# A change to a kernel

A Trainium2 kernel in raw Bass. Each change is traced through the code before it is run; then its result is given, and at the end why.

## The inputs

From the reference program:

~~~python
D_MODEL = 1024
BATCH = 1
SEQ = 256
DEPTH = 2
D_MLSTM = D_MODEL
N_MLSTM_HEADS = 4
MLSTM_HEAD_DIM = D_MLSTM // N_MLSTM_HEADS
D_CONV = D_MODEL
N_CONV_GROUPS = 8
D_MIX = D_MLSTM + D_CONV
D_IN_PROJ = 2 * D_MLSTM + 2 * D_CONV
MLSTM_CONV_K = 4
CONFORMER_CONV_K = 31
CHUNK = 128
D_FF = 4 * D_MODEL
N_ADA = 6
EPS = 1e-6
DEPTH_2 = 1
MEM_LEN = 256
RMS_EPS = 1e-6
NEG_INF = -1e30
FORCE = 1e6
POOL_WINDOWS = (2, 4, 8, 16)
POOL_GROUPS = len(POOL_WINDOWS)
POOL_GROUP_DIM = D_MODEL // 8
POOL_WIDTH = POOL_GROUPS * POOL_GROUP_DIM
NSA_HEADS = 16
NSA_KV_HEADS = 4
NSA_GROUP = NSA_HEADS // NSA_KV_HEADS
HEAD_DIM = 64
NSA_WIDTH = NSA_HEADS * HEAD_DIM
KV_WIDTH = NSA_KV_HEADS * HEAD_DIM
CMP_LEN = 32
CMP_STRIDE = 16
SEL_BLOCK = 64
N_SELECT = 16
WINDOW = 512
NSA_Q_BLOCK = 64
X_HEADS = 4
X_HEAD_DIM = 128
X_WIDTH = X_HEADS * X_HEAD_DIM
N_BUCKETS = 32
MAX_DISTANCE = 128
PEER_HEADS = 8
N_KEYS = 128
N_EXPERTS = N_KEYS * N_KEYS
PEER_QDIM = 256
PEER_HALF = PEER_QDIM // 2
def setup_inputs(seed=0):
    out = dict(first_inputs(seed))
    for name, value in second_inputs(seed + 1).items():
        if name != "x":
            out[name + "_2"] = value
    return out
def setup_inputs(seed=0):
    import zlib
    import numpy as np
    out = dict(_drawn_inputs(seed))
    spreads = {}
    factors = {'b_conv_m': 5.224,
     'g_mh': 3.716,
     'b_dw': 3.966,
     'g_cn': 2.967,
     'b_cn': 8.0,
     'pe_k_2': 64.0,
     'g_mem_2': 8.0,
     'g_ffn_2': 5.874,
     'rel_bias_2': 3.061,
     'pool_scale_2': 3.895}
    for name, (base, spread) in spreads.items():
        noise = np.random.default_rng([zlib.crc32(name.encode()), seed]).standard_normal(out[name].shape)
        drawn = base * np.exp(spread * noise) if base else spread * noise
        out[name] = __import__('jax').numpy.asarray(drawn.astype(out[name].dtype))
    for name, factor in factors.items():
        out[name] = (out[name] * factor).astype(out[name].dtype)
    return out
~~~

## The kernel

This version passes the check below. Parts that the changes do not touch are left out, as marked.

~~~python
from contextlib import ExitStack
import concourse.bass as bass
from concourse import mybir
ALU = mybir.AluOpType
ACT = mybir.ActivationFunctionType
AX = mybir.AxisListType
F32 = mybir.dt.float32
U32 = mybir.dt.uint32
P = 128
T = 256
D = 1024
CT = D // P
DEPTH = 2
H = 4
DH = 256
# ... lines 16 to 30 stand in the diff
NPC = 400
NH, G, R, HD = 16, 4, 4, 64
# ... lines 33 to 38 left out
PH, TOPK = 8, 16
# ... lines 40 to 64 left out
def second_weight(a, name):
    w_in = a["w_in_2"][0].rearrange("(k p) n -> p k n", p=P)
# ... lines 67 to 102 left out
def build_program(nc, a, out):
    ctx = ExitStack()
    with ctx:
        def sb(name, shape, dt=F32):
            return ctx.enter_context(nc.sbuf_tensor(name, shape, dt))
        ring = sb("ring", [P, RING, SLOT])
        xT = sb("xT", [P, CT, T])
        hT = sb("hT", [P, CT, T])
        tmp = sb("tmp", [P, CT, T])
        region = sb("region", [P, 32768])
        at = 0
# ... lines 114 to 117 left out
        U = cut(8192).rearrange("p (c t) -> p c t", t=T)
        xc = cut(2048).rearrange("p (c t) -> p c t", t=T)
# ... lines 120 to 123 left out
        ada_in = cut(4096).rearrange("p (b k n) -> p b k n", b=2, k=CT)
        ada_acc = cut(6144)
# ... lines 126 to 150 left out
        bias = [piece(26624, 2048).rearrange("p (h t) -> p h t", h=NH), piece(28672, 4096).rearrange("p (h t) -> p h t", h=NH)]
# ... lines 152 to 156 left out
        acc = piece(8192, 2048).rearrange("p (s d) -> p s d", s=2)
# ... lines 158 to 165 left out
        y = hT
        prow = qT.rearrange("p c t -> p (c t)")[:, 0:DEPTH * 4 * P].rearrange("p (l k q) -> p l k q", l=DEPTH, k=4)
        small = sb("small", [P, 3584])
# ... lines 169 to 176 stand in the diff
        ident = sb("ident", [P, P])
        ones = sb("ones", [P, P])
        eps_col = sb("eps_col", [P, 1])
        causal = sb("causal", [P, 2, T])
        wpg = small_piece(1504, 512).rearrange("p (g d) -> p g d", g=4)
        pick = small_piece(2048, 1024, CT).rearrange("p (h q) -> p h q", h=CT)
        rstd = sb("rstd", [P, T])
        gates = small_piece(3328, 256, 2 * H)
        vrow = small_piece(0, 256, CT)
        to_row = sb("to_row", [P, CT, CT])
# ... lines 187 to 229 left out
        ms = [ctx.enter_context(nc.psum_tensor(f"ms{i}", [P, 2, T], F32)) for i in range(2)]
        sems = {}
        def sem(name):
            if name not in sems:
                sems[name] = ctx.enter_context(nc.semaphore(name))
            return sems[name]
# ... lines 236 to 262 left out
        def _(sp):
            def load_params(l):
                r = prow[:, l]
                for dst, n, src in (
                    (B_ADA, 48, a["b_ada"]), (G_PRE_MIX, 8, a["g_pre_mix"]), (G_PRE_MLP, 8, a["g_pre_mlp"]),
                    (G_POST_MIX, 8, a["g_post_mix"]), (G_POST_MLP, 8, a["g_post_mlp"]), (B_CONV_M, 8, a["b_conv_m"]),
                    (G_MH, 8, a["g_mh"]), (B_DW, 8, a["b_dw"]), (G_CN, 8, a["g_cn"]), (B_CN, 8, a["b_cn"]),
                ):
                    sp.dma_start(r[dst:dst + n, 0, :], src[l].rearrange("(r q) -> r q", q=P)).then_inc(sem("params_in"), 16)
                wdw = a["w_dw"][l].rearrange("k (c q) -> (k c) q", q=P)
                sp.dma_start(r[:, 1, :], wdw[0:P, :]).then_inc(sem("params_in"), 16)
                sp.dma_start(r[0:120, 2, :], wdw[P:248, :]).then_inc(sem("params_in"), 16)
                sp.dma_start(r[0:32, 3, :], a["w_conv_m"][l].rearrange("k (c q) -> (k c) q", q=P)).then_inc(sem("params_in"), 16)
            sp.dma_start(c_rows, a["c"][0].rearrange("(r q) -> r q", q=P)).then_inc(sem("c_in"), 16)
            sp.dma_start(x_tok, a["x"][0].rearrange("(s p) d -> p s d", p=P)).then_inc(sem("x_in"), 16)
            for l in range(DEPTH):
                load_params(l)
                if l == 0:
                    for j in range(4):
# ... lines 282 to 288 stand in the diff
                    sp.dma_start(wqkv[:, m], w[l].rearrange("h (c p) e -> p (h c) e", p=P)).then_inc(sem("wqkv_in"), 16)
                sp.dma_start(wg[:, :, :], a["w_gates"][l].rearrange("(j p h) g -> p j (h g)", p=P, h=H)).then_inc(sem("wg_in"), 16)
                sp.dma_start(bg[:, :], a["b_gates"][l].rearrange("(g o) -> g o", o=1)).then_inc(sem("wg_in"), 16)
            for lo, n, src in ((G_MIX2, 8, a["g_mix_2"][0]), (G_MEM2, 8, a["g_mem_2"][0]), (G_FFN2, 8, a["g_ffn_2"][0]),
                               (POOL_SC2, 4, a["pool_scale_2"][0])):
                sp.dma_start(prow2[lo:lo + n, :], src.rearrange("(r q) -> r q", q=P)).then_inc(sem("params2_in"), 16)
            for m, src in enumerate((a["pe_k_2"][0], a["pe_v_2"][0])):
                for h in range(2):
                    sp.dma_start(pe_raw[:, m, h, :], src).then_inc(sem("params2_in"), 16)
            for n, (name, l, j) in enumerate(jobs):
                if n >= RING:
                    sp.wait_ge(sem("slot_used"), n - RING + 1)
                dst = ring[:, n % RING, :]
                if name in ("w_in", "w_ff1"):
                    src = a[name][l].rearrange("(k p) n -> p k n", p=P)[:, :, 256 * j:256 * j + 256]
                    dst = dst.rearrange("p (k n) -> p k n", n=256)
                elif name == "w_out":
                    src = a[name][l].rearrange("(k p) n -> p k n", p=P)[:, :, P * j:P * j + P]
                    dst = dst.rearrange("p (k n) -> p k n", n=P)
                elif name in ("q0", "q1", "q2", "q3"):
                    gp, rp = divmod(int(name[1]), 2)
                    w = a["w_in_2"][0].rearrange("(k p) n -> p k n", p=P)
                    dst = dst.rearrange("p (k r h d) -> p k r h d", r=2, h=2, d=HD)
                    for r in range(2):
                        for hf in range(2):
                            c = 512 + 256 * (2 * gp + hf) + P * rp + HD * r
                            sp.dma_start(dst[:, :, r, hf, :], w[:, :, c:c + HD]).then_inc(ring_full[n % RING], 16)
                    continue
                elif l == 2:
                    src = second_weight(a, name)
                    dst = dst.rearrange("p (k n) -> p k n", n=src.shape[2])
                else:
# ... lines 321 to 327 stand in the diff
            for s in range(2):
                sp.wait_ge(sem("out_ready"), s + 1)
                sp.dma_start(out[0, P * s:P * s + P, :], h_tok[:, s, :]).then_inc(sem("out_done"), 16)
            sp.wait_ge(sem("out_done"), 32)
        @block.gpsimd
        def _(pool):
# ... lines 334 to 337 left out
            nc.gpsimd.memset(ones[:, :], 1.0)
# ... lines 339 to 355 left out
            def load(n):
# ... lines 357 to 405 stand in the diff
            pool.dma_start(rel[0:N_BUCKETS, :], a["rel_bias_2"]).then_inc(sem("bias_in"), 16)
            pool.wait_ge(sem("mix_ready"), DEPTH * CT)
# ... lines 408 to 413 left out
            pool.dma_start(bias_dram.rearrange("p h u -> h p u"), bias_w[0:NH, :].unsqueeze(1).broadcast_to([NH, P, 512])).then_inc(sem("bias_out"), 16)
            pool.wait_ge(sem("bias_out"), 16)
            for s in range(2):
                n = P * (s + 1)
                src = bass.AP(tensor=bias_dram.tensor, offset=255 - P * s, ap=[[NH * 512 - 1, P], [512, NH], [1, n]])
                pool.dma_start(bias[s], src).then_inc(sem("toeplitz_in"), 16)
            pool.wait_ge(sem("memT_ready"), 1)
            pool.dma_start(rc, a["rcount"].partition_broadcast(P)).then_inc(sem("rcount_in"), 16)
            pool.wait_ge(sem("x_ready"), 2 * DEPTH * CT)
# ... lines 423 to 425 left out
            total = 2 * PH * TOPK
# ... lines 427 to 438 left out
        def _(pe):
            bank = 0
            emptied = {"proj_drained": 0, "merge_drained": 0}
            emptied_at = []
            def take_bank(by="proj_drained", other=False):
                nonlocal bank
                if bank >= 2 and not other:
                    pe.wait_ge(sem(emptied_at[bank - 2][0]), emptied_at[bank - 2][1])
# ... lines 447 to 471 left out
            pe.wait_ge(sem("params_in"), 16 * 13 * DEPTH)
            pe.wait_ge(sem("std_ready"), 1)
            for l in range(DEPTH):
                b = ms[l][:, :, :].rearrange("p s t -> p (s t)")
                for k, n, c0 in ((0, W_DW, 0), (1, P, W_DW), (2, 120, W_DW + P), (3, 32, W_CONV)):
# ... lines 477 to 485 left out
            pe.wait_ge(sem("params_kept"), 2)
# ... lines 487 to 494 stand in the diff
                    if first_wait is not None and m == 0:
                        pe.wait_ge(sem("h_ready"), first_wait + k + 1)
                    i = nc.tensor.matmul(b[:, m, :], w[:, k, P * m:P * m + P], hT[:, k, :], start=(k == 0), stop=(k == CT - 1))
                if m == 1:
                    i.then_inc(sem("slot_used"), 1)
            def wide(name, l, js, first_wait=None):
                for j in js:
# ... lines 502 to 515 stand in the diff
                pe.wait_ge(sem("proj_drained"), bank)
                for m in (2, 0, 1):
                    if m == 0:
                        pe.wait_ge(sem("xc_ready"), l + 1)
                    for h in range(H):
                        b = take_bank()
                        for e in range(2):
                            for d in range(2):
                                src = U if m == 2 else xc
# ... lines 525 to 527 left out
                    if m == 2:
                        for s in range(2):
                            for hp in range(2):
                                b = take_bank()
                                for h in range(2):
                                    for d in range(2):
                                        c = 2 * (2 * hp + h) + d
                                        i = nc.tensor.matmul(b[:, h, :], U[:, c, P * s:P * s + P], wqkv[:, 2, c, :],
# ... lines 536 to 538 left out
                pe.wait_ge(sem("proj_drained"), bank)
# ... lines 540 to 546 left out
                i.then_inc(sem("gates_made"), 1)
# ... lines 548 to 554 stand in the diff
                i.then_inc(sem("r_turned"), 1)
                for h in range(H):
# ... lines 557 to 563 stand in the diff
                                     rows[:, :, :].rearrange("p a t -> p (a t)"), start=True, stop=True).then_inc(sem("rows_spread"), 1)
# ... lines 565 to 570 left out
                    z = ("w_in", l, 5 + h)
# ... lines 572 to 598 left out
                def out_half(j, b, half):
                    w = ring_slot(("w_out", l, j)).rearrange("p (k n) -> p k n", n=P)
                    for k in range(8 * half, 8 * half + 8):
# ... lines 602 to 605 left out
                        i = nc.tensor.matmul(b[:, 0, :], w[:, k, :], U[:, 8 + k, :], start=(k == 0), stop=(k == 15))
                    if half:
                        i.then_inc(sem("slot_used"), 1)
# ... lines 609 to 616 stand in the diff
                        i.then_inc(sem("gn_summed"), 1)
# ... lines 618 to 620 left out
                    i = nc.tensor.matmul(ms[0][0:CT, 0, :], to_row[:, c, :], tmp[:, c, :], start=(c == 0), stop=(c == CT - 1))
                i.then_inc(sem("var_made"), 1)
                take_bank(other=True)
                begun.append(ms[1])
                out_half(2, begun[2], 0)
                pe.wait_ge(sem("var_inverse"), 2 * l + 2)
                for c in range(CT):
                    i = nc.tensor.matmul(st[:, c, :], pick[:, c, :], vrow, start=True, stop=True)
                    if c % 2:
                        i.then_inc(sem("gn_spread"), 1)
                for j in range(8):
                    if j < len(begun):
                        b = begun[j]
                    else:
# ... lines 635 to 643 stand in the diff
                    if j % 2 == 0:
                        b = take_bank()
                    for k in range(16):
# ... lines 647 to 652 stand in the diff
                        for s in range(2):
# ... lines 654 to 661 left out
            def columns(name, src, h_first=False, by="proj_drained", k_tiles=CT, tiles=(0, 1), last=True):
                w = second_slot(name).rearrange("p (k n) -> p k n", k=k_tiles)
                b = take_bank(by)
                for n, m in enumerate(tiles):
                    for k in range(k_tiles):
                        if h_first and n == 0:
                            pe.wait_ge(sem("h_ready"), 4 * CT + k + 1)
# ... lines 669 to 832 left out
            for j in range(PH):
                w = second_slot(f"peer_q{j}").rearrange("p (k n) -> p k n", k=CT)
                b = take_bank()
                for m in range(2):
                    for k in range(CT):
                        if j == 0 and m == 0:
                            pe.wait_ge(sem("h_ready"), 5 * CT + k + 1)
# ... lines 840 to 845 left out
        def _(act):
            steps = 0
            def link(i):
                nonlocal steps
                steps += 1
                i.then_inc(sem("act_step"), 1)
                act.wait_ge(sem("act_step"), steps)
            norms = 0
            bank = 0
            qkv = 0
            def norm(src, x_at=None):
# ... lines 857 to 866 left out
                nc.scalar.activation(rstd[:, :], ms[0][:, 0, :], ACT.Sqrt, bias=eps_col[:, 0:1], scale=1.0 / D).then_inc(sem("std_ready"), 1)
            act.wait_ge(sem("c_turned"), 1)
            nc.scalar.activation(c_act[:, :], ms[0][:, 0, 0:CT], ACT.Silu).then_inc(sem("c_ready"), 1)
            act.wait_ge(sem("x_turned"), 1)
            nc.scalar.copy(xT[:, :, :], st[:, :, :]).then_inc(sem("x_kept"), 1)
# ... lines 872 to 874 left out
            for l in range(DEPTH):
                act.wait_ge(sem("params_turned"), l + 1)
                b = ms[l][:, :, :].rearrange("p s t -> p (s t)")
                nc.scalar.copy(pc[:, l, :], b[:, 0:NPC]).then_inc(sem("params_kept"), 1)
            act.wait_ge(sem("params2_turned"), 1)
            nc.scalar.copy(pc2[:, :], ms[0][:, 0, 0:28])
            nc.scalar.copy(pe_T[:, :, :].rearrange("p m i -> p (m i)"), ms[0][:, 1, 0:2 * CMP_LEN]).then_inc(sem("params2_kept"), 1)
            act.wait_ge(sem("params2_kept"), 1)
            def drain(dst, func, n=2, job=None, other=None):
                nonlocal bank, qkv
# ... lines 885 to 889 left out
                i = nc.scalar.activation(dst, (other or pj[bank % 2])[:, 0:n, :], func)
                i.then_inc(sem("proj_drained"), 1)
# ... lines 892 to 903 stand in the diff
                nc.scalar.activation(tmp[:, c, :], y[:, c, :], ACT.Square).then_inc(sem("squares"), 1)
            def drain_u(l, js):
                for j in js:
                    drain(U[:, 2 * j:2 * j + 2, :], ACT.Sigmoid if j >= 12 or 4 <= j < 8 else ACT.Copy, job=("w_in", l, j))
# ... lines 908 to 923 stand in the diff
                act.wait_ge(sem("gates_made"), l + 1)
                nc.scalar.activation(gates[:, :], ms[0][0:2 * H, 0, :], ACT.Identity, bias=bg[:, 0:1]).then_inc(sem("gates_kept"), 1)
# ... lines 926 to 930 left out
                nc.scalar.activation(fgr[:, 2, :], fgr[:, 1, :], ACT.Ln, bias=ones[0:H, 0:1]).then_inc(sem("softplus"), 1)
                drain_u(l, [4])
# ... lines 933 to 936 left out
                for h in range(H):
# ... lines 938 to 945 left out
                    if h < 3:
                        drain_u(l, [5 + h])
                for h in range(H):
                    act.wait_ge(sem("hm_centred"), H * l + h + 1)
                    nc.scalar.activation(hT[:, 2 * h:2 * h + 2, :], tmp[:, 2 * h:2 * h + 2, :], ACT.Square).then_inc(sem("hm_squared"), 1)
                act.wait_ge(sem("var_made"), 2 * l + 1)
                nc.scalar.activation(vrow, ms[0][0:CT, 0, :], ACT.Sqrt, bias=eps_col[0:CT, 0:1], scale=1.0 / DH).then_inc(sem("var_std"), 1)
                for b in range(4):
                    act.wait_ge(sem("gn_centred"), 4 * l + b + 1)
                    nc.scalar.activation(tmp[:, 2 * b:2 * b + 2, :], U[:, 16 + 2 * b:18 + 2 * b, :], ACT.Square).then_inc(sem("gn_squared"), 1)
                act.wait_ge(sem("var_made"), 2 * l + 2)
                nc.scalar.activation(vrow, ms[0][0:CT, 0, :], ACT.Sqrt, bias=eps_col[0:CT, 0:1], scale=1.0 / P).then_inc(sem("var_std"), 1)
                for c in range(CT):
                    if c % 2 == 0:
                        act.wait_ge(sem("gn_scaled"), 4 * l + c // 2 + 1)
                    nc.scalar.activation(U[:, 16 + c, :], U[:, 16 + c, :], ACT.Silu, bias=pc[:, l, B_CN + c:B_CN + c + 1],
                                         scale=pc[:, l, G_CN + c:G_CN + c + 1]).then_inc(sem("mix_ready"), 1)
                for c in range(CT):
# ... lines 964 to 970 stand in the diff
                    link(nc.scalar.activation(link_dst, pj[bank % 2][:, :, :], ACT.Relu))
                    nc.scalar.activation(link_dst, link_dst, ACT.Square).then_inc(sem("proj_drained"), 1)
                    bank += 1
                if l == DEPTH - 1:
# ... lines 975 to 977 left out
                    nc.scalar.activation(mstat[:, 1, :], mstat[:, 0, :], ACT.Sqrt, bias=eps_col[:, 0:1], scale=1.0 / D).then_inc(sem("mem_std"), 1)
                for c in range(CT):
                    drain_y(c, ("w_ff2", l, 2 * c + 1))
                if l == DEPTH - 1:
# ... lines 982 to 988 left out
            def drain2(dst, name, func=ACT.Copy, shape=None):
# ... lines 990 to 995 left out
                return nc.scalar.activation(dst, src, func).then_inc(sem("proj_drained"), 1)
# ... lines 997 to 1002 left out
            act.wait_ge(sem("proj_drained"), bank)
            act.sem_inc(sem("cmpT_kept"), 1)
# ... lines 1005 to 1012 left out
            nc.scalar.activation(bgate[:, :, :].rearrange("p s n -> p (s n)"), pj[bank_of()][:, 0, 0:96], ACT.Sigmoid).then_inc(sem("proj_drained"), 1)
# ... lines 1014 to 1025 left out
            act.wait_ge(sem("proj_drained"), bank)
            act.sem_inc(sem("vx_kept"), 1)
            turned = 0
            for u, (g, s) in enumerate(UNITS):
# ... lines 1030 to 1052 left out
                            i.then_inc(sem("proj_drained"), 1)
                            bank += 1
                        act.wait_ge(sem("proj_drained"), bank)
# ... lines 1056 to 1064 left out
                            act.wait_ge(sem("proj_drained"), bank)
# ... lines 1066 to 1070 left out
                        nc.scalar.copy(probsT[:, m, j].rearrange("p r t -> p (r t)"), pj[bank_of()][:, :, :].rearrange("p a t -> p (a t)")).then_inc(sem("proj_drained"), 1)
# ... lines 1072 to 1075 left out
                    nc.scalar.copy(pcmpT[0:nb, :, :].rearrange("p r t -> p (r t)"), pj[bank_of()][0:nb, :, :].rearrange("p a t -> p (a t)")).then_inc(sem("proj_drained"), 1)
                    bank += 1
                act.wait_ge(sem("proj_drained"), bank)
# ... lines 1079 to 1085 left out
                i.then_inc(sem("proj_drained"), 1)
                bank += 1
                act.wait_ge(sem("proj_drained"), bank)
                act.sem_inc(sem("o_kept"), 1)
            act.sem_inc(sem("attention_done"), 1)
# ... lines 1091 to 1095 left out
            for j in range(PH):
# ... lines 1097 to 1099 left out
                act.sem_inc(sem("proj_drained"), 1)
# ... lines 1101 to 1103 left out
                if j < 2:
                    act.wait_ge(sem("tok_turned"), j + 1)
                    nc.scalar.copy((h_tok, acc)[j].rearrange("p s d -> p (s d)"), st[:, :, :].rearrange("p c t -> p (c t)")).then_inc(sem("tok_kept"), 1)
# ... lines 1107 to 1111 left out
            for s in range(2):
                act.wait_ge(sem("acc_ready"), s + 1)
                link(nc.scalar.activation(h_tok[:, s, :], acc[:, s, :], ACT.Square, accum_out=mstat[:, 0, s:s + 1]))
                nc.scalar.activation(mstat[:, 1, s:s + 1], mstat[:, 0, s:s + 1], ACT.Sqrt, bias=eps_col[:, 0:1], scale=1.0 / D).then_inc(sem("last_std"), 1)
        @block.vector
        def _(dve):
            steps = 0
            norms = 0
            def count(i):
                nonlocal steps
                steps += 1
                i.then_inc(sem("dve_step"), 1)
                return steps
            def link(i):
                dve.wait_ge(sem("dve_step"), count(i))
            def rsqrt_finish():
                nonlocal norms
                norms += 1
                dve.wait_ge(sem("std_ready"), norms)
                link(nc.vector.reciprocal(rstd[:, :], rstd[:, :]))
            def over_channels(t):
                return t.unsqueeze(1).broadcast_to([P, CT, T])
            def col(l, at, c):
                return pc[:, l, at + c:at + c + 1]
            def pre_norm(l, which):
# ... lines 1137 to 1143 stand in the diff
            def post_norm(l, which):
# ... lines 1145 to 1151 stand in the diff
                        nc.vector.tensor_tensor(xT[:, c - 1, :], xT[:, c - 1, :], y[:, c - 1, :], ALU.add).then_inc(sem("x_ready"), 1)
                dve.wait_ge(sem("dve_step"), scaled[-1])
# ... lines 1154 to 1177 stand in the diff
                dve.wait_ge(sem(f"ada_first{j}"), 16)
                acc_j = ada_acc[:, 512 * j:512 * j + 512]
                for k in range(CT):
                    w = ada_first[j // 2][:, k, 512 * (j % 2):512 * (j % 2) + 512]
                    if k == 0:
                        i = nc.vector.tensor_scalar(acc_j, w, c_act[:, 0:1], None, ALU.mult)
                    else:
                        i = nc.vector.scalar_tensor_tensor(acc_j, w, c_act[:, k:k + 1], acc_j, ALU.mult, ALU.add)
                    if k < CT - 1:
                        link(i)
                i.then_inc(sem("first_partial"), 1)
            dve.wait_ge(sem("consts"), 1)
            dve.wait_ge(sem("consts2"), 1)
            dve.wait_ge(sem("params2_kept"), 1)
# ... lines 1192 to 1214 stand in the diff
                link(nc.vector.tensor_tensor(lrow[:, 2, :], gates[0:H, :], lrow[:, 3, :], ALU.subtract))
# ... lines 1216 to 1224 stand in the diff
                    dve.wait_ge(sem("en_kept"), hn + 1)
# ... lines 1226 to 1238 stand in the diff
                    link(nc.vector.tensor_tensor(den[:, :], den[:, :], en_b[:, :], ALU.max))
                    link(nc.vector.reciprocal(den[:, :], den[:, :]))
                    nc.vector.tensor_tensor(tmp[:, 2 * h:2 * h + 2, :], st[:, 6:8, :], den[:, :].unsqueeze(1).broadcast_to([P, 2, T]), ALU.mult).then_inc(sem("head_done"), 1)
                for h in range(H):
                    dve.wait_ge(sem("hm_summed"), H * l + (2 if h < 2 else 4))
# ... lines 1244 to 1253 stand in the diff
                    nc.vector.tensor_tensor(U[:, 8 + 2 * b:10 + 2 * b, :], tmp[:, 2 * b:2 * b + 2, :], U[:, 8 + 2 * b:10 + 2 * b, :],
                                            ALU.mult).then_inc(sem("mlstm_ready"), 1)
                scaled = []
                for b in range(4):
                    for c in (2 * b, 2 * b + 1):
                        i = nc.vector.scalar_tensor_tensor(tmp[:, c, :], tmp[:, c, :], col(l, G_MH, c), st[:, c // 2, :], ALU.mult, ALU.mult)
                    scaled.append(count(i))
# ... lines 1261 to 1267 stand in the diff
                                                   ALU.mult, ALU.add).then_inc(sem("gn_centred"), 1)
                dve.wait_ge(sem("var_std"), 2 * l + 2)
                nc.vector.reciprocal(vrow, vrow).then_inc(sem("var_inverse"), 1)
# ... lines 1271 to 1278 stand in the diff
                    for t in range(2):
# ... lines 1280 to 1284 left out
            def gain_norm(g, n):
                rsqrt_finish()
                for c in range(CT):
                    i = nc.vector.scalar_tensor_tensor(hT[:, c, :], xT[:, c, :], pc2[:, g + c:g + c + 1], rstd[:, :], ALU.mult, ALU.mult)
                    i.then_inc(sem("h_ready"), 1)
                dve.wait_ge(sem("h_ready"), n * CT)
                dve.sem_inc(sem("rstd_used"), 1)
            dve.wait_ge(sem("x_ready"), 2 * DEPTH * CT)
# ... lines 1293 to 1301 left out
            dve.wait_ge(sem("proj_drained"), GATE_BANK)
# ... lines 1303 to 1305 left out
            def merge(job, tiles, branch, how):
# ... lines 1307 to 1314 left out
                dst = merged[:, tiles:tiles + 2, :]
# ... lines 1316 to 1319 left out
                nc.vector.tensor_tensor(dst, dst, g, ALU.add).then_inc(sem("merge_drained"), 1)
            for u, (g, s) in enumerate(UNITS):
# ... lines 1322 to 1326 left out
                if g == "x":
                    link(nc.vector.tensor_scalar(pb[:, 0], st[:, 0:R, :], float(P) ** -0.5, None, ALU.mult))
                    dve.sem_inc(sem("scores_kept"), 1)
# ... lines 1330 to 1345 left out
                if u == 1:
# ... lines 1347 to 1350 left out
                    for k in range(4):
                        sh, dst = 1 << k, win[k % 2]
# ... lines 1353 to 1419 left out
            total = 2 * PH * TOPK
# ... lines 1421 to 1472 left out
~~~

## The check

Each version is built for the chip and then run in the instruction-level simulator with its race detector on. The run must end, and the outputs must be finite and agree with the reference within bounds. A version can fail by a data race, a semaphore race, a deadlock, NaN or inf, wrong values, a read of memory that it has not written, or a refusal by the build. The simulator fills memory that was never written with NaN and refuses most reads of bytes that still belong to an earlier tile.

## Change 1, to the kernel above

~~~diff
--- before.py
+++ after.py
@@ -16,15 +16,14 @@
 FF = 4 * D
 KM = 4
 KC = 31
-DVE_TILES = (7, 6)
 NEG = -1e30
 EPS = 1e-6
 SLOT = 2048
 RING = 4
 ADA_CHUNKS = 24
-POOL_CONV_STEPS = [KC * (CT - n) + KC - 1 for n in DVE_TILES]
 FIRST_CHUNKS = 8
-W_IN_ORDER = [0, 1, 2, 3] + list(range(8, 16)) + [4, 5, 6, 7]
+W_IN_ORDER = [8, 12, 9, 13, 10, 14, 11, 15, 0, 1, 2, 3, 4, 5, 6, 7]
+MODS = 128
 B_ADA, G_PRE_MIX, G_PRE_MLP, G_POST_MIX, G_POST_MLP = 0, 48, 56, 64, 72
 B_CONV_M, G_MH, B_DW, G_CN, B_CN = 80, 88, 96, 104, 112
 W_DW, W_CONV = 120, 368
@@ -169,8 +168,8 @@
         def small_piece(lo, n, rows=P):
             return small[0:rows, lo:lo + n]
         pc = sb("pc", [P, DEPTH, NPC])
-        modc = sb("modc", [P, 48])
-        mod_scale = sb("mod_scale", [P, 4, CT])
+        modc = sb("modc", [P, DEPTH, 48])
+        mod_scale = sb("mod_scale", [P, DEPTH, 4, CT])
         c_act = sb("c_act", [P, CT])
         wg = sb("wg", [P, 6, H * 2 * H])
         bg = sb("bg", [2 * H, 1])
@@ -282,7 +281,7 @@
                         sp.dma_start(ada_first[j // 2][:, :, 512 * (j % 2):512 * (j % 2) + 512],
                                      a["w_ada"][0].rearrange("(k p) n -> p k n", p=P)[:, :, 512 * j:512 * j + 512]).then_inc(sem(f"ada_first{j}"), 16)
             def load_layer(l):
-                sp.wait_ge(sem("mod_first"), 1)
+                sp.wait_ge(sem("mod_summed"), 1)
                 if l:
                     sp.wait_ge(sem("head_done"), H * l)
                 for m, w in enumerate((a["w_q"], a["w_k"], a["w_v"])):
@@ -321,7 +320,7 @@
                     src = a[name][l].rearrange("(k p) n -> p k n", p=P)[:, 16 * (j % 2):16 * (j % 2) + 16, P * (j // 2):P * (j // 2) + P]
                     dst = dst.rearrange("p (k n) -> p k n", n=P)
                 sp.dma_start(dst, src).then_inc(ring_full[n % RING], 16)
-                if name == "w_in" and j == (3 if l == 0 else 11):
+                if name == "w_in" and j == 3:
                     load_layer(l)
             sp.wait_ge(sem("slot_used"), len(jobs))
             sp.dma_start(g_fin, a["g_final_2"].partition_broadcast(P)).then_inc(sem("g_fin_in"), 16)
@@ -357,49 +356,12 @@
                 l, j = divmod(n, ADA_CHUNKS)
                 src = a["w_ada"][l].rearrange("(k p) n -> p k n", p=P)[:, :, 256 * j:256 * j + 256]
                 pool.dma_start(ada_in[:, n % 2], src).then_inc(sem(f"ada_full{n % 2}"), 16)
-            conv_steps = 0
-            def conv_rest(l, products):
-                nonlocal conv_steps
-                pool.wait_ge(sem("glu_ready"), l + 1)
-                first = DVE_TILES[l]
-                src, dst = U[:, 24 + first:32], U[:, 16 + first:24]
-                for back in range(KC):
-                    for i in range(CT - first):
-                        at_ = W_DW + (KC - 1 - back) * CT + first + i
-                        wc, bc = pc[:, l, at_:at_ + 1], pc[:, l, B_DW + first + i:B_DW + first + i + 1]
-                        if back == 0:
-                            nc.gpsimd.tensor_scalar(dst[:, i, :], src[:, i, :], wc, bc, ALU.mult, ALU.add).then_inc(sem("pool_conv_step"), 1)
-                        else:
-                            nc.gpsimd.tensor_scalar(products[:, i, 0:T - back], src[:, i, 0:T - back], wc, None, ALU.mult).then_inc(sem("pool_conv_step"), 1)
-                        conv_steps += 1
-                    pool.wait_ge(sem("pool_conv_step"), conv_steps)
-                    if back:
-                        nc.gpsimd.tensor_tensor(dst[:, :, back:T], dst[:, :, back:T], products[:, 0:CT - first, 0:T - back], ALU.add).then_inc(sem("pool_conv_step"), 1)
-                        conv_steps += 1
-                        pool.wait_ge(sem("pool_conv_step"), conv_steps)
-            total = DEPTH * ADA_CHUNKS
-            load(FIRST_CHUNKS)
-            pool.wait_ge(sem("c_ready"), 1)
-            step = 0
-            for n in range(FIRST_CHUNKS, total):
-                l, j = divmod(n, ADA_CHUNKS)
-                if l and j == 0:
-                    conv_rest(l - 1, ada_in[:, (n + 1) % 2])
-                if n + 1 < total:
-                    load(n + 1)
-                pool.wait_ge(sem(f"ada_full{n % 2}"), 16 * ((n - FIRST_CHUNKS) // 2 + 1))
-                if l and j == 0:
-                    pool.wait_ge(sem("mod_summed"), l)
-                acc = ada_acc[:, 256 * j:256 * j + 256]
-                w = ada_in[:, n % 2]
-                c_wide = c_act[:, :].unsqueeze(2).broadcast_to([P, CT, 256])
-                for dst, x0, x1, op in ((w, w, c_wide, ALU.mult), (w[:, 0:4], w[:, 0:4], w[:, 4:8], ALU.add),
-                                        (w[:, 0:2], w[:, 0:2], w[:, 2:4], ALU.add), (acc, w[:, 0], w[:, 1], ALU.add)):
-                    nc.gpsimd.tensor_tensor(dst, x0, x1, op).then_inc(sem("ada_step"), 1)
-                    step += 1
-                    pool.wait_ge(sem("ada_step"), step)
-            conv_rest(DEPTH - 1, ada_in[:, 0])
-            pool.wait_ge(sem("mod_summed"), DEPTH)
+            pool.wait_ge(sem("ada_first3"), 16)
+            for n in range(FIRST_CHUNKS, DEPTH * ADA_CHUNKS):
+                if n >= FIRST_CHUNKS + 2:
+                    pool.wait_ge(sem("ada_used"), n - FIRST_CHUNKS - 1)
+                load(n)
+            pool.wait_ge(sem("mod_kept"), 4)
             pool.dma_start(memtok, a["mem_2"][0].rearrange("(s p) d -> p s d", p=P)).then_inc(sem("mem_in"), 16)
             pool.wait_ge(sem("head_done"), H * DEPTH)
             pool.dma_start(onehot[0:N_BUCKETS, :], a["onehot"]).then_inc(sem("bias_in"), 16)
@@ -487,8 +449,8 @@
             for m in range(2 * FIRST_CHUNKS):
                 if m % 4 == 0:
                     pe.wait_ge(sem("first_partial"), m // 4 + 1)
-                i = nc.tensor.matmul(ms[1][:, 0, m:m + 1], ada_acc[:, P * m:P * m + P], ones[:, 0:1], start=True, stop=True)
-            i.then_inc(sem("mod_first"), 1)
+                i = nc.tensor.matmul(ms[0][:, 1, MODS + m:MODS + m + 1], ada_acc[:, P * m:P * m + P], ones[:, 0:1], start=True, stop=True)
+            i.then_inc(sem("mod_summed"), 1)
             def wide_tile(job, m, b, first_wait=None):
                 w = ring_slot(job).rearrange("p (k n) -> p k n", n=256)
                 for k in range(CT):
@@ -502,14 +464,13 @@
                     b = take_bank()
                     for m in range(2):
                         wide_tile((name, l, j), m, b, first_wait if j == js[0] else None)
-            def sum_modulation(l, first, last, signal):
-                pe.wait_ge(sem("ada_step"), 4 * (ADA_CHUNKS * l + last // 2 - FIRST_CHUNKS))
+            def sum_modulation(l, first, last):
+                pe.wait_ge(sem("ada_used"), ADA_CHUNKS * l + last // 2 - FIRST_CHUNKS)
                 for m in range(first, last):
-                    i = nc.tensor.matmul(ms[1][:, 0, m:m + 1], ada_acc[:, P * m:P * m + P], ones[:, 0:1], start=True, stop=True)
-                i.then_inc(sem(signal), 1)
+                    i = nc.tensor.matmul(ms[0][:, 1, MODS + m:MODS + m + 1], ada_acc[:, P * m:P * m + P], ones[:, 0:1], start=True, stop=True)
+                i.then_inc(sem("mod_summed"), 1)
             for l in range(DEPTH):
                 if l:
-                    sum_modulation(l, 0, 2 * FIRST_CHUNKS, "mod_first")
                     norm_sum()
                 wide("w_in", l, W_IN_ORDER[:12], 16 * l)
                 pe.wait_ge(sem("wqkv_in"), 48 * (l + 1))
@@ -548,7 +509,6 @@
                 pe.wait_ge(sem("gates_kept"), l + 1)
                 nc.tensor.matmul(ms[0][0:H, 1, :], ident[0:2 * H, H:2 * H], gates[:, :], start=True, stop=True).then_inc(sem("fg_moved"), 1)
                 wide("w_in", l, [4])
-                sum_modulation(l, 2 * FIRST_CHUNKS, 48, "mod_summed")
                 pe.wait_ge(sem("rows_ready"), l + 1)
                 for s in range(2):
                     i = nc.tensor.transpose(ms[0][:, 0, H * s:H * s + H], lrow[:, 2, P * s:P * s + P], ident[0:H, 0:H])
@@ -557,7 +517,6 @@
                     hn = l * H + h
                     if h == 0:
                         pe.wait_ge(sem("rcol_kept"), l + 1)
-                        pe.wait_ge(sem("mod_kept"), l + 1)
                     else:
                         pe.wait_ge(sem("head_done"), hn)
                     nc.tensor.matmul(ms[0][:, :, :].rearrange("p a t -> p (a t)"), pick[0:H, h, :],
@@ -609,8 +568,7 @@
                 begun = [take_bank(), take_bank()]
                 for j in range(2):
                     out_half(j, begun[j], 0)
-                pe.wait_ge(sem("conv_ready"), l + 1)
-                pe.wait_ge(sem("pool_conv_step"), sum(POOL_CONV_STEPS[:l + 1]))
+                pe.wait_ge(sem("conv_ready"), 4 * (l + 1))
                 for c in range(CT):
                     i = nc.tensor.matmul(st[:, c, :], ones[:, :], U[:, 16 + c, :], start=True, stop=True)
                     if c % 2:
@@ -635,9 +593,16 @@
                         b = take_bank()
                         out_half(j, b, 0)
                     out_half(j, b, 1)
+                    if l == 0 and j == 5:
+                        sum_modulation(0, 16, 40)
                 norm_sum()
                 norm_sum()
-                wide("w_ff1", l, list(range(16)), 16 * l + 8)
+                if l == 0:
+                    wide("w_ff1", l, list(range(6)), 16 * l + 8)
+                    sum_modulation(0, 40, 48)
+                    wide("w_ff1", l, list(range(6, 16)))
+                else:
+                    wide("w_ff1", l, list(range(16)), 16 * l + 8)
                 pe.wait_ge(sem("proj_drained"), bank)
                 for j in range(16):
                     w = ring_slot(("w_ff2", l, j)).rearrange("p (k n) -> p k n", n=P)
@@ -647,6 +612,8 @@
                         kk = 16 * (j % 2) + k
                         i = nc.tensor.matmul(b[:, 0, :], w[:, k, :], U[:, kk, :], start=(kk == 0), stop=(kk == 31))
                     i.then_inc(sem("slot_used"), 1)
+                    if l == 0 and j == 13:
+                        sum_modulation(1, 0, 48)
                 if l == DEPTH - 1:
                     pe.wait_ge(sem("mem_scaled"), 1)
                     for c in range(CT):
@@ -892,12 +859,12 @@
                 bank += 1
                 return i
             h_tiles = 0
-            def finish_h(shift):
+            def finish_h(l, shift):
                 nonlocal h_tiles
                 for c in range(CT):
                     h_tiles += 1
                     act.wait_ge(sem("h_scaled"), h_tiles)
-                    nc.scalar.activation(hT[:, c, :], hT[:, c, :], ACT.Identity, bias=modc[:, shift + c:shift + c + 1]).then_inc(sem("h_ready"), 1)
+                    nc.scalar.activation(hT[:, c, :], hT[:, c, :], ACT.Identity, bias=modc[:, l, shift + c:shift + c + 1]).then_inc(sem("h_ready"), 1)
             def drain_y(c, job, other=None):
                 i = drain(y[:, c:c + 1, :], ACT.Copy, 1, job, other)
                 act.wait_ge(sem("proj_drained"), bank)
@@ -908,16 +875,15 @@
             for l in range(DEPTH):
                 if l:
                     norm(xT, CT * (2 * l - 1))
-                finish_h(0)
-                drain_u(l, W_IN_ORDER[:8])
-                act.wait_ge(sem("conv_m_ready"), l + 1)
-                nc.scalar.activation(xc[:, :, :], xc[:, :, :], ACT.Silu).then_inc(sem("xc_ready"), 1)
-                drain_u(l, W_IN_ORDER[8:12])
+                finish_h(l, 0)
+                drain_u(l, W_IN_ORDER[:12])
                 for h in range(H):
                     drain(vT[:, 2 * h:2 * h + 2, :], ACT.Copy)
                 for s in range(2):
                     for hp in range(2):
                         drain(vtok[:, s, 512 * hp:512 * hp + 512].rearrange("p (a t) -> p a t", a=2), ACT.Copy)
+                act.wait_ge(sem("conv_m_ready"), l + 1)
+                nc.scalar.activation(xc[:, :, :], xc[:, :, :], ACT.Silu).then_inc(sem("xc_ready"), 1)
                 for dst in (qT, kT):
                     for h in range(H):
                         drain(dst[:, 2 * h:2 * h + 2, :], ACT.Copy)
@@ -964,7 +930,7 @@
                     drain_y(c, ("w_out", l, c), ms[1] if c == 2 else None)
                 norm(y)
                 norm(xT, CT * 2 * l)
-                finish_h(24)
+                finish_h(l, 24)
                 for j in range(16):
                     link_dst = U[:, 2 * j:2 * j + 2, :]
                     act.wait_ge(sem("slot_used"), job_at[("w_ff1", l, j)] + 1)
@@ -1137,7 +1103,7 @@
                 if l or which:
                     rsqrt_finish()
                 for c in range(CT):
-                    i = nc.vector.scalar_tensor_tensor(hT[:, c, :], xT[:, c, :], mod_scale[:, which, c:c + 1], rstd[:, :], ALU.mult, ALU.mult)
+                    i = nc.vector.scalar_tensor_tensor(hT[:, c, :], xT[:, c, :], mod_scale[:, l, which, c:c + 1], rstd[:, :], ALU.mult, ALU.mult)
                     i.then_inc(sem("h_scaled"), 1)
                 dve.wait_ge(sem("h_scaled"), (2 * l + (which == 1) + 1) * CT)
                 dve.sem_inc(sem("rstd_used"), 1)
@@ -1145,7 +1111,7 @@
                 rsqrt_finish()
                 scaled = []
                 for c in range(CT):
-                    scaled.append(count(nc.vector.scalar_tensor_tensor(y[:, c, :], y[:, c, :], mod_scale[:, which, c:c + 1], rstd[:, :],
+                    scaled.append(count(nc.vector.scalar_tensor_tensor(y[:, c, :], y[:, c, :], mod_scale[:, l, which, c:c + 1], rstd[:, :],
                                                                        ALU.mult, ALU.mult)))
                     if c:
                         dve.wait_ge(sem("dve_step"), scaled[c - 1])
@@ -1154,24 +1120,53 @@
                 nc.vector.tensor_tensor(xT[:, CT - 1, :], xT[:, CT - 1, :], y[:, CT - 1, :], ALU.add).then_inc(sem("x_ready"), 1)
                 dve.sem_inc(sem("rstd_used"), 1)
             last = {}
-            def tap(l, dst, src, taps, w, bias, back, signal=None, tiles=CT):
-                for c in range(tiles):
+            def tap(l, dst, src, taps, w, bias, back, tiles, signal=None):
+                for c in tiles:
                     wc = col(l, w, (taps - 1 - back) * CT + c)
                     if back == 0:
                         i = nc.vector.tensor_scalar(dst[:, c, :], src[:, c, :], wc, col(l, bias, c), ALU.mult, ALU.add)
                     else:
                         dve.wait_ge(sem("dve_step"), last[c])
                         i = nc.vector.scalar_tensor_tensor(dst[:, c, back:T], src[:, c, 0:T - back], wc, dst[:, c, back:T], ALU.mult, ALU.add)
-                    if signal and c == tiles - 1:
+                    if signal and c == tiles[-1]:
                         i.then_inc(sem(signal), 1)
                     else:
                         last[c] = count(i)
-            done_taps = 0
-            def long_taps(l, n):
-                nonlocal done_taps
-                for back in range(done_taps, min(done_taps + n, KC)):
-                    tap(l, U[:, 16:24], U[:, 24:32], KC, W_DW, B_DW, back, "conv_ready" if back == KC - 1 else None, DVE_TILES[l])
-                done_taps = min(done_taps + n, KC)
+            def long_conv(l, pair):
+                a, b = U[:, 16 + 2 * pair:18 + 2 * pair, :], U[:, 24 + 2 * pair:26 + 2 * pair, :]
+                dve.wait_ge(sem("proj_drained"), 64 * l + 2 * pair + 2)
+                link(nc.vector.tensor_tensor(b, a, b, ALU.mult))
+                for back in range(KC):
+                    tap(l, U[:, 16:24], U[:, 24:32], KC, W_DW, B_DW, back, (2 * pair, 2 * pair + 1), "conv_ready" if back == KC - 1 else None)
+            def short_conv(l):
+                dve.wait_ge(sem("proj_drained"), 64 * l + 12)
+                for back in range(KM):
+                    tap(l, xc, U[:, 0:8], KM, W_CONV, B_CONV_M, back, range(CT), "conv_m_ready" if back == KM - 1 else None)
+            ada_at = FIRST_CHUNKS
+            def ada_chunks(n):
+                nonlocal ada_at
+                for at in range(ada_at, ada_at + n):
+                    j = at % ADA_CHUNKS
+                    acc_j = ada_acc[:, 256 * j:256 * j + 256]
+                    dve.wait_ge(sem(f"ada_full{at % 2}"), 16 * ((at - FIRST_CHUNKS) // 2 + 1))
+                    for k in range(CT):
+                        w = ada_in[:, at % 2, k, :]
+                        if k == 0:
+                            i = nc.vector.tensor_scalar(acc_j, w, c_act[:, 0:1], None, ALU.mult)
+                        else:
+                            i = nc.vector.scalar_tensor_tensor(acc_j, w, c_act[:, k:k + 1], acc_j, ALU.mult, ALU.add)
+                        if k < CT - 1:
+                            link(i)
+                    i.then_inc(sem("ada_used"), 1)
+                ada_at += n
+            def modulation(l, sums, first, last_col, kinds):
+                dve.wait_ge(sem("mod_summed"), sums)
+                link(nc.vector.tensor_tensor(modc[:, l, first:last_col], ms[0][:, 1, MODS + first:MODS + last_col], pc[:, l, B_ADA + first:B_ADA + last_col], ALU.add))
+                for n in kinds:
+                    src, g, one = ((8, G_PRE_MIX, 1.0), (32, G_PRE_MLP, 1.0), (16, G_POST_MIX, 0.0), (40, G_POST_MLP, 0.0))[n]
+                    i = nc.vector.scalar_tensor_tensor(mod_scale[:, l, n, :], modc[:, l, src:src + 8], one, pc[:, l, g:g + 8], ALU.add, ALU.mult)
+                link(i)
+                dve.sem_inc(sem("mod_kept"), 1)
             rsqrt_finish()
             dve.wait_ge(sem("c_ready"), 1)
             for j in range(4):
@@ -1192,23 +1187,18 @@
             dve.wait_ge(sem("params_kept"), 2)
             dve.wait_ge(sem("x_kept"), 1)
             for l in range(DEPTH):
-                def modulation(first, last_col, kinds):
-                    link(nc.vector.tensor_tensor(modc[:, first:last_col], ms[1][:, 0, first:last_col], pc[:, l, B_ADA + first:B_ADA + last_col], ALU.add))
-                    for n in kinds:
-                        src, g, one = ((8, G_PRE_MIX, 1.0), (32, G_PRE_MLP, 1.0), (16, G_POST_MIX, 0.0), (40, G_POST_MLP, 0.0))[n]
-                        i = nc.vector.scalar_tensor_tensor(mod_scale[:, n, :], modc[:, src:src + 8], one, pc[:, l, g:g + 8], ALU.add, ALU.mult)
-                    link(i)
-                dve.wait_ge(sem("mod_first"), l + 1)
-                modulation(0, 16, (0,))
+                if l == 0:
+                    modulation(0, 1, 0, 16, (0,))
                 pre_norm(l, 0)
-                dve.wait_ge(sem("proj_drained"), 64 * l + 4)
-                for back in range(KM):
-                    tap(l, xc, U[:, 0:8], KM, W_CONV, B_CONV_M, back, "conv_m_ready" if back == KM - 1 else None)
-                dve.wait_ge(sem("proj_drained"), 64 * l + 12)
-                nc.vector.tensor_tensor(U[:, 24:32, :], U[:, 16:24, :], U[:, 24:32, :], ALU.mult).then_inc(sem("glu_ready"), 1)
-                dve.wait_ge(sem("glu_ready"), l + 1)
-                done_taps = 0
-                long_taps(l, 19)
+                if l == 0:
+                    ada_chunks(3)
+                long_conv(l, 0)
+                long_conv(l, 1)
+                if l == 0:
+                    ada_chunks(1)
+                long_conv(l, 2)
+                short_conv(l)
+                long_conv(l, 3)
                 dve.wait_ge(sem("softplus"), l + 1)
                 link(nc.vector.scalar_tensor_tensor(lrow[:, 0, :], fgr[:, 0, :], 0.0, fgr[:, 2, :], ALU.min, ALU.subtract))
                 link(nc.vector.tensor_tensor_scan(lrow[:, 3, :], lrow[:, 0, :], zrow[:, :], 0.0, ALU.add, ALU.add))
@@ -1216,9 +1206,6 @@
                 link(nc.vector.tensor_tensor_scan(lrow[:, 0, :], lrow[:, 2, :], zrow[:, :], 0.0, ALU.max, ALU.add))
                 nc.vector.tensor_scalar(rows[:, 0, :], lrow[:, 0, :], -1.0, None, ALU.mult)
                 nc.vector.tensor_tensor(lrow[:, 1, :], lrow[:, 3, :], lrow[:, 0, :], ALU.add).then_inc(sem("m_ready"), 1)
-                dve.wait_ge(sem("mod_summed"), l + 1)
-                modulation(16, 48, (1, 2, 3))
-                dve.sem_inc(sem("mod_kept"), 1)
                 dve.wait_ge(sem("rcol_kept"), l + 1)
                 for h in range(H):
                     hn = l * H + h
@@ -1226,13 +1213,11 @@
                     for s in range(2):
                         i = nc.vector.scalar_tensor_tensor(wlog[:, s, P * s:T], ms[0][:, 0, P * s:T], rcol[:, s, h:h + 1], causal[:, s, P * s:T], ALU.add, ALU.add)
                     i.then_inc(sem("wlog_ready"), 1)
-                    long_taps(l, 1)
                     dve.wait_ge(sem("w_ready"), hn + 1)
                     dve.wait_ge(sem("scores_made"), hn + 1)
                     for s in range(2):
                         i = nc.vector.scalar_tensor_tensor(sT[:, s, P * s:T], ms[1][:, s, P * s:T], DH ** -0.5, wlog[:, s, P * s:T], ALU.mult, ALU.mult)
                     i.then_inc(sem("s_ready"), 1)
-                    long_taps(l, 1)
                     dve.wait_ge(sem("num_made"), hn + 1)
                     link(nc.vector.tensor_scalar(den[:, :], st[:, 4, :], -1.0, None, ALU.mult))
                     link(nc.vector.tensor_tensor(den[:, :], den[:, :], st[:, 4, :], ALU.max))
@@ -1244,10 +1229,8 @@
                     for e in range(2):
                         i = nc.vector.scalar_tensor_tensor(tmp[:, 2 * h + e, :], st[:, h, :], -1.0 / DH, tmp[:, 2 * h + e, :], ALU.mult, ALU.add)
                     i.then_inc(sem("hm_centred"), 1)
-                long_taps(l, 1)
                 dve.wait_ge(sem("var_std"), 2 * l + 1)
                 nc.vector.reciprocal(vrow, vrow).then_inc(sem("var_inverse"), 1)
-                long_taps(l, 1)
                 dve.wait_ge(sem("hm_spread"), l + 1)
                 def times_z(b):
                     dve.wait_ge(sem("dve_step"), scaled[b])
@@ -1261,7 +1244,6 @@
                     if b:
                         times_z(b - 1)
                 times_z(3)
-                long_taps(l, KC)
                 for b in range(4):
                     dve.wait_ge(sem("gn_summed"), 4 * l + b + 1)
                     nc.vector.scalar_tensor_tensor(U[:, 16 + 2 * b:18 + 2 * b, :], st[:, 2 * b:2 * b + 2, :], -1.0 / P, U[:, 16 + 2 * b:18 + 2 * b, :],
@@ -1271,8 +1253,16 @@
                 for b in range(4):
                     dve.wait_ge(sem("gn_spread"), 4 * l + b + 1)
                     nc.vector.tensor_tensor(U[:, 16 + 2 * b:18 + 2 * b, :], U[:, 16 + 2 * b:18 + 2 * b, :], st[:, 2 * b:2 * b + 2, :], ALU.mult).then_inc(sem("gn_scaled"), 1)
+                if l == 0:
+                    ada_chunks(8)
+                    modulation(0, 2, 16, 40, (1, 2))
                 post_norm(l, 2)
                 pre_norm(l, 1)
+                if l == 0:
+                    ada_chunks(4)
+                    modulation(0, 3, 40, 48, (3,))
+                    ada_chunks(ADA_CHUNKS)
+                    modulation(1, 4, 0, 48, (0, 1, 2, 3))
                 if l == DEPTH - 1:
                     dve.wait_ge(sem("mem_std"), 1)
                     link(nc.vector.reciprocal(mstat[:, 1, :], mstat[:, 1, :]))
~~~

### Trace

1. Hunks in order.
 - Constants: `DVE_TILES` and `POOL_CONV_STEPS` go, `W_IN_ORDER` is reordered, `MODS = 128` is new.
 - `modc` and `mod_scale` gain a layer dimension.
 - `load_layer` waits on `mod_summed` instead of `mod_first`; its trigger is `j == 3` in both layers.
 - Pool loses the convolution and the ada arithmetic; it only loads chunks, paced by `ada_used`.
 - PE writes the modulation sums to `ms[0][:, 1, MODS + m]` instead of `ms[1][:, 0, m]`, and the later sums move into w_out, w_ff1 and w_ff2. The `mod_kept` wait and the `pool_conv_step` wait go.
 - ACT: `finish_h(l, shift)`, and the Silu of `xc` moves after the V drains.
 - DVE: `long_conv`, `short_conv`, `ada_chunks` and `modulation` replace the taps and the old modulation.

2. Space. `modc` grows 192 B and `mod_scale` 128 B per partition, so the growth is small. Every printed use is indexed by `l`: `finish_h`, `pre_norm`, `post_norm`, `modulation`.

3. Do the new w_in order and the drain counts agree? Drains 1 and 2 are j=8 (Copy, `U[:,16:18]`) and j=12 (Sigmoid, `U[:,24:26]`). `long_conv(l, 0)` waits for `64*l + 2` and pair 3 for `64*l + 8`. Per layer the drains are 12+4+4+8+1+3 = 32, then 8+16+8 = 32, giving 64. `short_conv` waits for 12, after j=0..3. The counts match.

4. Convolution chains. `link(... b, a, b, MULT)` completes before tap 0 overwrites `a`. Each later tap waits `last[c]`. `conv_ready` rises once per pair, so 4 per layer, and PE waits `4 * (l + 1)`. Tile 2·pair's last tap precedes the signalling one on the strict FIFO VectorE queue. The removed Pool wait has no producer left to cover.

5. Does moving Silu deadlock? PE issues V first (`m == 2`), and only `m == 0` waits `xc_ready`. ACT drains 4 + 4 V banks, then waits `conv_m_ready`. DVE's `short_conv` needs only drain 12, so the chain is closed by `64 * l + 12`.

6. Chunk pacing. Pool loads 8 and 9, and chunk 10 waits `ada_used >= 1`, the completion of chunk 8 in the same half. The final load, n=47, waits 38, which covers chunk 45. DVE waits `ada_full0` at 16 for chunk 8 and 32 for chunk 10; that second DMA cannot start before chunk 8 is consumed, so no two DMAs in flight share a semaphore. DVE processes 3+1+8+4+24 = 40. PE waits 40//2−8 = 12 at w_out j=5, 48//2−8 = 16 in w_ff1, and 24+24−8 = 40 at w_ff2 j=13. DVE reaches 12 before `modulation(0, 2, ...)` needs sum 2, 16 after `pre_norm(0, 1)`, and 40 after sum 3. No cycle appears.

7. `ada_acc` reuse. Chunk 24 rewrites columns 0:256, read by the first sum; DVE has passed `mod_summed` 1. Chunks from 32 on rewrite columns of sums 2 and 3, both waited for. `modulation` ranges 0:16, 16:40, 40:48 cover kinds 0, (1,2), 3; shift 24:32 is inside the second. Values look right.

8. `load_layer` needs `mod_summed` 1, raised before the layer loop; for l=1 `head_done` 4 is long met. Pool's `mod_kept` 4 comes at the end of layer 0's DVE pre-w_ff2 work. No hang.

9. The moved PSUM target at the start. `ms[i]` is `[P, 2, T]` fp32, 2 KiB, so `ms[0]` is one bank and its halves share it. ACT reads `ms[0][:, 0, 0:28]` and `ms[0][:, 1, 0:2 * CMP_LEN]` for `pc2` and `pe_T`, then raises `params2_kept`. The new sums write `ms[0][:, 1, 128..143]` after `pe.wait_ge(sem("params_kept"), 2)` and `first_partial`. Do those imply `params2_kept`? `params_kept` 2 precedes the `pc2` copies on ACT. `first_partial` comes from DVE after `c_ready` and `ada_first{j}`; DVE's `params2_kept` wait stands after that loop. So neither orders PE behind ACT's reads. Columns differ (0:64 against 128:144), so no bytes overlap, but the bank and quadrants are the same. The Trainium skill's PSUM page says any TensorE write beside a ScalarE access in one bank and quadrant collides, disjoint columns included. Lines 477–485 are left out, so an extra wait there cannot be excluded.

10. Can the two meet in time? SP issues 8 MB of `ada_first` before layer 1's parameters and params2, and PE needs all of `params_in`. By then `first_partial` 1 is likely raised, so PE can go straight from the transposes to the sums while ACT copies.

11. The removed `mod_kept` wait. After `sum_modulation(0, 16, 40)` PE does j=6, 7 and then `norm_sum()`, whose result ACT reads at `ms[0][:, 0, :]`. DVE reads `ms[0][:, 1, 144:168]` in `modulation(0, 2, ...)`, after 8 chunks of work. The printed `norm_sum` callers carry no wait on `mod_kept`; its body is left out, but it is unchanged and had no such read in its bank before. The `squares` it sums come from ACT, which follows `drain_y` and does not wait for DVE here. So PE's writes and DVE's read of one bank look unordered. `modulation(1, 4, ...)` against the norm sum after w_ff2 has the same form.

12. Is bank granularity respected elsewhere? DVE waits `en_kept` before reading `ms[0][:, 0, ...]` for `wlog`, though `en_b` is used only later, and `hm_summed` is waited as 2 for `h < 2`, a whole bank pair. The passing code keeps whole banks ordered.

13. Sums between sums. `sum(0, 40, 48)` follows `ada_used` 16, after `modulation(0, 2)`; `sum(1, 0, 48)` follows 40, after `modulation(0, 3)`. These are ordered. `start=True` clears the bank's bits, but no `ms[0]` group is open at those points.

14. Weighing. Arithmetic, counts and progress hold. The remaining fault is the shared bank `ms[0]`: first the initial modulation sums against ACT's `pc2`/`pe_T` reads, then `norm_sum` against `modulation`. A PSUM bank conflict is forecast. The doubt is the omitted lines, and whether disjoint columns are flagged.

Verdict before the run: it fails with a data race (chance of passing: 39 in 100).

### Result

The version failed with a data race.

~~~text
PsumBankConflict: PSUM bank conflict (core 0): PE WRITE(ms0) and the earlier Activation READ(ms0) both use PSUM bank 6, partitions 0-31, and nothing orders them: the earlier instruction is Activation instruction #15 and engine PE is only synchronized with Activation instructions through #13.
Prior Instruction I-7144 : ACT TensorCopy out=[dt.float32@pe_T_set:[[64, 128], [1, 64]]] in=[dt.float32@ms0_set+256:[[512, 128], [1, 64]]]  update:S[params2_kept]++1
Current Instruction I-2675 :  PE Matmult wait:S[first_partial]>=1 out=[dt.float32@ms0_set+384:[[512, 128], [1, 1]]] in=[dt.float32@ones_set:[[128, 128], [1, 1]], dt.float32@region_set+26624:[[32768, 128], [1, 128]]] start_tensor_calc=True stop_tensor_calc=True tile_size=(128, 128) tile_position=(0, 0) 
~~~

## Trying a fix

Step 9 found it: the write at `ms0_set+384` waits on `first_partial`, which leaves the `pe_T` read (Activation #15, synchronized only through #13) unordered. PE needs `params2_kept`. Step 11's two later `norm_sum` conflicts need `mod_kept` 2 and 4 before PE reuses bank 6.

~~~diff
--- before.py
+++ after.py
@@ -447,4 +447,5 @@
             i.then_inc(sem("params2_turned"), 1)
             pe.wait_ge(sem("params_kept"), 2)
+            pe.wait_ge(sem("params2_kept"), 1)
             for m in range(2 * FIRST_CHUNKS):
                 if m % 4 == 0:
@@ -596,4 +597,6 @@
                     if l == 0 and j == 5:
                         sum_modulation(0, 16, 40)
+                if l == 0:
+                    pe.wait_ge(sem("mod_kept"), 2)
                 norm_sum()
                 norm_sum()
@@ -615,4 +618,6 @@
                     if l == 0 and j == 13:
                         sum_modulation(1, 0, 48)
+                if l == 0:
+                    pe.wait_ge(sem("mod_kept"), 4)
                 if l == DEPTH - 1:
                     pe.wait_ge(sem("mem_scaled"), 1)
~~~

The `pe_T` copy had already run when PE reached the reported write, so its transposes precede the new wait and no cycle should arise. `mod_kept` 2 and 4 need sums 2 and 4, issued before their waits, and put `norm_sum` behind the DVE reads. No buffer grows. The remaining risk is an aliased region or another bank conflict in left-out lines, exposed by the changed conv order; that risk is moderate. Chance of passing: 80 in 100.

The patched version passed the check.

The run confirms the repair as a whole (not run on a chip). `params2_kept` cures the reported pair and keeps the sums in `ms[0]`. No run tested the two `mod_kept` waits alone. They rest on an inference: the body of `norm_sum`, and its call right after w_ff2, are left out, and no message reports "Step 11's two later `norm_sum` conflicts".

## Why change 1 failed

`params_kept` 2 covers ACT only through the second `pc` copy, and `first_partial` is raised before DVE's own `params2_kept` wait. Before the change the sums went to `ms[1][:, 0, m:m + 1]`. ACT reads `ms[1]` in the second `pc` copy, so `params_kept` 2 protected them.

The deciding rule, by bank × quadrant and not by address, is in the Trainium skill's PSUM page. By it, an overlap on a chip raises `PSUM_COLLISION` and can corrupt the values read.

The trace in hindsight. Step 9 decided it. The message confirms that no wait in the left-out lines closes the gap, and that disjoint columns are flagged.

Step 8 is false in "`mod_kept` 4 comes at the end of layer 0's DVE pre-w_ff2 work": `modulation(1, 4, ...)` waits for `mod_summed` 4, raised only after w_ff2 `j == 13`. Its conclusion of no hang stands.

Step 10's timing was a guess. Step 11 rested on the unseen body of `norm_sum`. The patched version waits for `mod_kept` there, so its pass does not show whether that conflict existed.

To carry over. When a change moves a matmul result into another PSUM tensor, list every other engine's accesses to that bank in the quadrants written, earlier and later ones, and check that each is ordered against the matmul, disjoint columns included.
